# A change to a kernel

A Trainium2 kernel in raw Bass for eight cores. Each change is traced through the code before it is run; then its result is given, and at the end why.

## The inputs

From the reference program:

~~~python
D_MODEL = 2048
BATCH = 16
SEQ = 256
DEPTH = 1
DEC_BATCH = 8
DEC_SEQ = 1024
PAST_LEN = 512
GRID_W = 64
N_HEADS = 16
N_KV_HEADS = 4
HEAD_DIM = 128
ROPE_THETA = 10000.0
Q_BLOCK = 128
N_RET_HEADS = 8
RET_KEY_DIM = 128
RET_VAL_DIM = 256
RET_CHUNK = 128
D_FF = ((8 * D_MODEL // 3 + 255) // 256) * 256
EPS = 1e-6
ATTN_Q = N_HEADS * HEAD_DIM
ATTN_KV = N_KV_HEADS * HEAD_DIM
RET_QK = N_RET_HEADS * RET_KEY_DIM
RET_V = N_RET_HEADS * RET_VAL_DIM
IN_SPLITS = (ATTN_Q, ATTN_KV, ATTN_KV, RET_QK, RET_QK, RET_V, RET_V, D_MODEL, D_MODEL)
IN_OFFSETS = tuple(sum(IN_SPLITS[:i + 1]) for i in range(len(IN_SPLITS) - 1))
N_IN = sum(IN_SPLITS)
kernel_name = 'hybrid_gqa_retention_prefix_dit_step'
def setup_inputs(seed: int = 0) -> dict:
    key = jax.random.key(seed)
    ks = jax.random.split(key, 32)
    f32 = jnp.float32
    def nrm(k, shape, scale):
        return jax.random.normal(k, shape, f32) * scale
    base_decay = jnp.log(2.0 ** (5.0 + jnp.arange(N_RET_HEADS, dtype=f32)) - 1.0)
    return {
        'x_prompt': nrm(ks[0], (BATCH, SEQ, D_MODEL), 1.0),
        'x_sample': nrm(ks[1], (DEC_BATCH, DEC_SEQ, D_MODEL), 1.0),
        'cache_attn_k': nrm(ks[2], (DEC_BATCH, DEPTH, PAST_LEN, N_KV_HEADS, HEAD_DIM), 1.0),
        'cache_attn_v': nrm(ks[3], (DEC_BATCH, DEPTH, PAST_LEN, N_KV_HEADS, HEAD_DIM), 1.0),
        'state_ret_fwd': nrm(ks[4], (DEC_BATCH, DEPTH, N_RET_HEADS, RET_KEY_DIM, RET_VAL_DIM), 0.5),
        'state_ret_bwd': nrm(ks[5], (DEC_BATCH, DEPTH, N_RET_HEADS, RET_KEY_DIM, RET_VAL_DIM), 0.5),
        'c': nrm(ks[6], (DEC_BATCH, D_MODEL), 1.0),
        'c_ctx': nrm(ks[7], (D_MODEL,), 1.0),
        'norm_attn': 1.0 + nrm(ks[8], (DEPTH, D_MODEL), 0.01),
        'norm_ffn': 1.0 + nrm(ks[9], (DEPTH, D_MODEL), 0.01),
        'w_mod': nrm(ks[10], (DEPTH, D_MODEL, 6 * D_MODEL), 0.5 * D_MODEL ** -0.5),
        'b_mod': nrm(ks[11], (DEPTH, 6 * D_MODEL), 0.01),
        'w_in': nrm(ks[12], (DEPTH, D_MODEL, N_IN), D_MODEL ** -0.5),
        'q_norm': 1.0 + nrm(ks[13], (DEPTH, HEAD_DIM), 0.01),
        'k_norm': 1.0 + nrm(ks[14], (DEPTH, HEAD_DIM), 0.01),
        'ret_decay_fwd': base_decay[None, :] + nrm(ks[15], (DEPTH, N_RET_HEADS), 0.01),
        'ret_decay_bwd': base_decay[None, :] + nrm(ks[16], (DEPTH, N_RET_HEADS), 0.01),
        'ret_norm': 1.0 + nrm(ks[17], (DEPTH, RET_V), 0.01),
        'w_branch_attn': nrm(ks[18], (DEPTH, ATTN_Q, D_MODEL), ATTN_Q ** -0.5),
        'w_branch_ret': nrm(ks[19], (DEPTH, RET_V, D_MODEL), RET_V ** -0.5),
        'w_out': nrm(ks[20], (DEPTH, D_MODEL, D_MODEL), D_MODEL ** -0.5),
        'w_ffn_gate': nrm(ks[21], (DEPTH, D_MODEL, D_FF), D_MODEL ** -0.5),
        'w_ffn_up': nrm(ks[22], (DEPTH, D_MODEL, D_FF), D_MODEL ** -0.5),
        'w_ffn_down': nrm(ks[23], (DEPTH, D_FF, D_MODEL), D_FF ** -0.5),
        'final_norm': 1.0 + nrm(ks[24], (D_MODEL,), 0.01),
    }
~~~

## The kernel

This version passes the check below. Parts that the changes do not touch are left out, as marked.

~~~python
import itertools
import math
from contextlib import ExitStack
import numpy as np
import concourse.bass as bass
import concourse.mybir as mybir
from concourse.bass_utils import run_bass_kernel_spmd
F32 = mybir.dt.float32
BF16 = mybir.dt.bfloat16
I32 = mybir.dt.int32
AF = mybir.ActivationFunctionType
ALU = mybir.AluOpType
# ... lines 13 to 17 left out
NT = 12
# ... lines 19 to 26 left out
TILES = {
    "w_mod": [(0, 16, 256 * i, 256) for i in range(48)],
    "w_in": _w_in_tiles(),
# ... lines 30 to 36 left out
def win_idx(c0):
    if c0 < 3072:
        return 2 * (c0 // 512)
    return 12 + (c0 - 3072) // 256
def tile_offsets(name):
    offs, o = [], 0
    for (_, nk, _, nc_) in TILES[name]:
# ... lines 44 to 46 left out
def pack_weight(name, W):
    W = np.asarray(W, dtype=np.float32)
    if name == "w_in":
# ... lines 50 to 61 left out
class Plan:
    def __init__(self):
# ... lines 64 to 67 left out
        self.held = set()
        self.rot = 0
        self.nload = [0] * 11
# ... lines 71 to 74 left out
    def add(self, *item):
        self.items.append(item)
# ... lines 77 to 84 left out
    def pool(self, lst, v=1, a=0, hold=False):
        while lst[self.rot % len(lst)] in self.held:
            self.rot += 1
        i = lst[self.rot % len(lst)]
        self.rot += 1
        if hold:
            self.held.add(i)
        return self.bank(i, v, a)
    def load(self, name, idx, s=None):
# ... lines 94 to 96 left out
        ld = Load()
        self.nload[s] += 1
        ld.s, ld.val, ld.name, ld.idx, ld.after = s, 16 * self.nload[s], name, idx, self.slot_reader[s]
        ld.early = 0
        self.add("wload", ld)
        return ld
    def pair(self, name, i0, s0=None):
        return [self.load(name, i0 + i, None if s0 is None else s0 + i) for i in range(2)]
    def read(self, ld, u):
        self.slot_reader[ld.s] = u
    def read_early(self, ld):
        self.nearly += 1
        ld.early = self.nearly
        self.slot_reader[ld.s] = self.nearly
    def add_slot(self, s):
        self.wlist.insert(self.wrot, s)
def weave(main, main_total, fill, fill_total):
    want, got, alive = 0.0, 0.0, True
    for w in main:
        want += w / main_total * fill_total
        while alive and got < want:
            c = next(fill, None)
            if c is None:
                alive = False
            else:
                got += c
    if alive:
        for _ in fill:
            pass
ALLB = [0, 1, 2, 3, 4, 5, 6, 7]
NPT = 26
CHAIN_W = 7 * 1.4 + 4 * 0.8 + 3 * 0.8 + 6 * 3.5 + 3 * 1.0
def make_plan():
    P = Plan()
    modq = [c + 8 * i for c in range(8) for i in range(2)] + list(range(16, 48))
    P.mod = {}
    P.xtr = {}
    nstart = [0]
    def mod_step(u, s):
        cblk = modq.pop(0)
        ld = P.load("w_mod", cblk, s)
        P.add("mod", cblk, ld, u)
        P.read(ld, u)
        P.mod[cblk] = u
    def start_slot():
        n = nstart[0]
        nstart[0] += 1
        return (4, 5, 6, 0, 1)[n % 5] if n < 10 else (4, 5, 6)[n % 3]
    def x_trans(t):
        P.xtr[t] = (P.bank(6, 0, 1), P.bank(7, 1, 0))
        P.add("xtrans", t, *P.xtr[t])
    P.add("setup")
    for t in range(4):
        P.add("xload", t)
    P.add("xnorm", 0)
    for t in range(8):
        if t + 1 < 8:
            P.add("xnorm", t + 1)
        if t + 4 < 8:
            P.add("xload", t + 4)
        x_trans(t)
        mod_step(P.bank(t % 4), start_slot())
    kpair = P.pair("w_in", win_idx(2048), 7)
    P.add("tabs")
    KO = 6
    kuse = [None] * 8
    def mods_to(n):
        while 48 - len(modq) < n:
            mod_step(P.bank(6 + len(modq) % 2), start_slot())
    vpair = None
    mods_to(2)
    P.add("modulate", 0)
    for c in range(8):
        if c < 7:
            mods_to(2 * c + 4)
            P.add("modulate", c + 1)
        if c == 6:
            vpair = P.pair("w_in", win_idx(2560), 0)
            for t in range(8, 10):
                P.add("xload", t)
        for t in range(KO):
            if c == 0:
                kuse[t] = P.bank(t, 1, 1)
            P.add("pmm", kpair, t, kuse[t], 2 * c, 2)
    for t in range(KO):
        for ld in kpair:
            P.read(ld, kuse[t])
# ... lines 184 to 190 stand in the diff
            (P.kuse if role == "k" else P.quse[role])[t // 2] = u
            P.add("ztrans", i, t, u, role)
        for t in tiles:
            if t < pre:
                u = kuse[t]
            else:
                u = P.pool(banks, 1, 1, hold=True)
                for k0 in range(0, 16, step):
                    P.add("pmm", pair, t, u, k0, step)
                    if k0 + step < 16:
                        yield 0.216 * step
                    if k0 + 2 * step == 16 and scaled is not None and t % 2 == 1:
                        z_trans(scaled[0], scaled[1], P.pool(banks))
                        scaled = None
                        yield 0.45
                    if k0 + 2 * step == 16 and ready is not None and t % 2 == 0:
                        P.add("zrstd", ready[0] // 2)
                        rated = True
                P.held.discard(u.b)
                for ld in pair:
                    P.read(ld, u)
            if scaled is not None and t % 2 == 1:
                z_trans(scaled[0], scaled[1], P.pool(banks))
                scaled = None
            if ready is not None and t % 2 == 0:
                if not rated:
                    P.add("zrstd", ready[0] // 2)
                rated = False
                for a in range(2):
                    P.add("zscale", ready[0] + a, ready[1] + a, role)
                scaled, ready = ready, None
            i = nz[0]
            nz[0] += 1
            P.add("zfront", i, t, u, role)
            if t % 2 == 1:
# ... lines 226 to 232 stand in the diff
        yield 1.0
        for a in range(2):
            P.add("zscale", ready[0] + a, ready[1] + a, role)
        yield 1.0
        z_trans(ready[0], ready[1], P.pool(banks))
        yield 0.45
    P.rot = 6
    kg = proj_gen(kpair, range(8), "k", ALLB, pre=KO, step=16)
    P.vuse = {}
    def v_tile(t):
        onact = t % 2 == 0 or t >= 8
        u = P.pool(ALLB, 1 if t >= 8 or not onact else 0, 1 if onact else 0)
        P.vuse[t] = u
# ... lines 246 to 256 stand in the diff
                P.add("xnorm", tt)
                P.add("xload", tt + 2)
        if t == 3:
            for tt in (8, 9):
                x_trans(tt)
            mod_step(P.pool(ALLB), 4)
        if t == 4:
            for tt in (10, 11):
                P.add("xnorm", tt)
        if t == 6:
            for tt in (10, 11):
# ... lines 268 to 294 stand in the diff
    P.osn = {}
    def attn_gen():
        units = []
        for g in range(4):
            for hl in range(4):
                for qi in range(2):
                    ents = [("S", g, hl, qi, kt) for kt in list(range(8)) + list(range(12, 16))]
                    if qi == 0:
                        ents += [("P", g, hl, 0, j) for j in range(2)]
                    units.append(ents)
        steps = [e for ents in units for e in ents]
        suse = {}
        pt_reader = {}
        pvq, delayed = [], []
        nmm = [0]
        def emit_score(ix):
            kind, g, hl, qi, kt = steps[ix]
            suse[ix] = P.bank(ix % 3, 0, 1)
            P.score_last[g] = suse[ix]
            P.add("score", kind, g, hl, qi, kt, suse[ix])
        def quad_items(g, hl, blk, kts, ixs):
            un = nun[0]
            nun[0] += 1
            uses = [P.bank(3), P.bank(4)]
            P.ounit[un] = uses
            for i in range(4):
                for e, ix in enumerate(ixs):
                    yield ("mm", (uses[i // 2], i, e, len(ixs), ix % NPT, kts(i)[e], g, suse[ix]))
                if i % 2 == 1:
                    yield ("nrm", (un, i // 2, uses[i // 2]))
            for ix in ixs:
                pt_reader[ix % NPT] = uses[1]
            yield ("out", (un, 4 * g + hl, blk, uses))
        def run_item(kind, x):
            if kind == "mm":
                P.add("pv", *x)
                nmm[0] -= 1
            elif kind == "nrm":
                P.add("nrm", *x)
            else:
                delayed.append([3, x])
        def pop(n):
            while pvq and n > 0:
                kind, x = pvq.pop(0)
                run_item(kind, x)
                n -= kind == "mm"
            while pvq and pvq[0][0] != "mm":
                run_item(*pvq.pop(0))
        def tick():
            for d_ in delayed:
                d_[0] -= 1
            while delayed and delayed[0][0] <= 0:
                un, head, blk, uses = delayed.pop(0)[1]
                u = P.pool([5, 6, 7])
                P.osn[un] = u
                P.add("oout", un, head, blk, uses, u)
        emit_score(0)
        emit_score(1)
        ix = 0
        for ents in units:
            ne = len(ents)
            for e in range(ne):
                if ix + 2 < len(steps):
                    emit_score(ix + 2)
                P.add("exp", ix % NPT, suse[ix], pt_reader.get(ix % NPT))
                pop(-(-nmm[0] // (ne - e)))
                tick()
                ix += 1
                yield 1.0
            ixs = list(range(ix - ne, ix))
            g, hl, qi = ents[0][1:4]
            kts = list(range(8)) + list(range(12, 16))
            new = list(quad_items(g, hl, qi, lambda i: kts, ixs[0:12]))
            if qi == 0:
                new += list(quad_items(g, hl, 2, lambda i: [8 + 2 * (i // 2) + j for j in range(2)], ixs[12:14]))
            pvq.extend(new)
            nmm[0] = sum(1 for k_, _ in pvq if k_ == "mm")
        while pvq:
            pop(6)
            tick()
            yield 0.5
        while delayed:
            tick()
            yield 0.5
    P.vr = {}
    def v_gen(h, s, banks, step):
        ld = P.load("w_in", win_idx(5120 + 256 * h), s)
        for t in range(NT):
            onact = t % 2 == 0
            u = P.pool(banks, int(not onact), int(onact), hold=True)
            for k0 in range(0, 16, step):
                P.add("rvmm", ld, t, u, k0, step)
                if k0 + step < 16:
                    yield 0.109 * step
            P.held.discard(u.b)
            P.read(ld, u)
            P.vr[h, t] = (u, onact)
            P.add("rvout", h, t, u, onact)
            yield 0.109 * step
    def v01():
        P.add("decay", nz[0])
        for h in range(2):
            for x in v_gen(h, 2 + h, [5, 6, 7], 8):
                yield x
            if len(modq):
                mod_step(P.pool([5, 6, 7]), 4)
# ... lines 401 to 416 stand in the diff
    P.add("ret0", P.ounit[P.nunits - 1][1])
    RB = [0, 1, 5]
    nu = [nun[0]]
    nbo = [0]
    P.kr, P.qr, P.kz, P.sg = {}, {}, {}, {}
    P.ns = [0]
    P.sfb, P.sbb = {}, {}
    P.scs, P.head, P.oq = {}, {}, {}
    P.ont_reader = {}
    def bo_bank():
        i = (2, 3, 6)[nbo[0] % 3]
        nbo[0] += 1
        return P.bank(i)
    def rproj_gen(h):
        ld = P.load("w_in", win_idx(3072 + 256 * h))
        for nb in range(3):
            u = P.pool(RB, 0, 1)
            P.kr[h, nb] = u
            P.add("rk", h, nb, ld, u)
            yield 3.46
            u = P.pool(RB, 1, 1)
            P.qr[h, nb] = u
            P.add("rq", h, nb, ld, u)
            P.read(ld, u)
            yield 3.46
        if h == 0:
            P.add("build_dc")
        if h >= 2:
            for x in v_gen(h, None, RB, 16):
                yield x
        for c6 in range(2):
            u = P.pool(RB, 1, 1)
            P.kz[h, c6] = u
            P.add("kz", h, c6, u)
            yield 0.4
        ld = P.load("w_in", win_idx(7168 + 256 * h))
        for e in range(2):
            for nb in range(3):
                u = P.pool(RB, 0, 1)
                P.sg[h, e, nb] = u
                P.add("rg", h, e, nb, ld, u)
                P.read(ld, u)
                yield 3.46
    def rproj_time(h):
        return 12 * 3.46 + 0.8 + (20.9 if h >= 2 else 0.0)
    held_last = []
    def chain_gen(h):
        def umm(c, c2):
            u = P.bank((4, 7)[nu[0] % 2])
            nu[0] += 1
            P.add("umm", h, c, c2, u)
            return u
        def state_copies(c, c2):
            P.ns[0] += 2
            P.sfb[h, c], P.sbb[h, c2] = P.ns[0] - 1, P.ns[0]
            return P.ns[0]
        n0 = state_copies(0, 7)
        P.add("state0", h, n0)
        uprev = None
        for i in range(7):
            u = umm(i, 7 - i)
            before = P.ns[0] if i == 0 else nlast
            nlast = state_copies(i + 1, 6 - i)
            P.add("lstep", h, i, u, uprev, before)
            uprev = u
            yield 1.4
            if i == 2 and held_last:
                held_last.pop()()
                yield 0.8
            if i in (1, 2, 3, 4):
                s, j = (i - 1) // 2, (i - 1) % 2
                c0 = 8 + 2 * s
                if j == 0:
                    u = umm(c0, c0 + 1)
                    nsp = state_copies(c0 + 1, c0)
                    P.add("pstep0", h, s, u, nsp)
                    pfirst = u
                else:
                    u = umm(c0 + 1, c0)
                    P.add("pstep1", h, s, u, nsp, pfirst)
# ... lines 497 to 533 left out
    for _ in rproj_gen(0):
        pass
# ... lines 536 to 545 left out
    P.mTn, P.tbx = {}, {}
    P.ba, P.br = {}, {}
    P.op_last = None
# ... lines 549 to 552 left out
    def gate(kind, b, cg):
        ld = P.load("w_in", win_idx((9216 if kind == "a" else 11264) + 256 * cg))
# ... lines 555 to 560 left out
    P.gate = {}
# ... lines 562 to 575 left out
    def C_gen(b, late):
# ... lines 577 to 581 left out
        for kind, cg in order:
            for _ in (gate(kind, b, cg) if kind in "ar" else branch(kind, b, cg, 1 if late and cg == 1 else 0)):
# ... lines 584 to 586 left out
    P.sqn = {}
    nsq = [0]
    def out_proj(b):
        for n in range(4):
            ws = P.pair("w_out", 2 * n)
# ... lines 592 to 600 left out
        P.sqn[b] = nsq[0]
    P.h2tr = {}
    P.h2_reader = {}
# ... lines 604 to 620 left out
    def firstc(n):
        for _ in range(n):
            next(c0)
# ... lines 624 to 628 left out
    for _ in range(2):
        next(c0)
# ... lines 631 to 635 left out
    for v_ in c0:
        pass
    P.w9 = P.nload[9]
    P.add_slot(9)
    for b in range(3):
        if b > 0:
            tl = tail_steps(b - 1)
            next(tl)
            for v_ in C_gen(b, False):
                if v_ is not None and v_[1] >= 1:
                    next(tl, None)
# ... lines 647 to 655 left out
    P.merge_tb = ntb[0]
    P.add("load_bcf", P.op_last)
    P.add("load_bcg", 1, 2, ntb[0])
    P.hid = {}
    P.ysq = {}
    def ffn_up(b, tl):
        for ti in range(22):
# ... lines 663 to 673 left out
            if tl is not None and ti >= 1:
                next(tl, None)
# ... lines 676 to 710 left out
    P.w10 = P.nload[10]
    P.add_slot(10)
    for b in range(3):
        tl = None
        if b == 0:
            tl = tail_steps(2)
            next(tl)
# ... lines 718 to 728 left out
class NS:
    pass
# ... lines 731 to 753 left out
def pe_program(nc, T, S, P):
# ... lines 755 to 766 left out
    def xtrans(t, ua, ub):
# ... lines 768 to 770 left out
        for k8, u in enumerate((ua, ub)):
# ... lines 772 to 786 left out
    def pmm(pair, t, u, k0, n):
        if k0 == 0:
            bank_free(u)
        for k in range(k0, k0 + n):
            slot_full(pair[k // 8])
            h_ready(pe, S, t, k)
            ins = mm(pbk[u.b][:], lhsT=hT[:, k, t * 128:(t + 1) * 128], rhs=wv(pair[k // 8], 8, 512)[:, k % 8, :], start=k == 0, stop=k == 15)
        if k0 + n == 16:
            ins.then_inc(S.full[u.b], 1)
    def ztrans(i, t, u, role):
# ... lines 797 to 803 left out
    def vtile(pair, t, u, onact):
        pmm(pair, t, u, 0, 16)
# ... lines 806 to 889 left out
    def umm(h, c, c2, u):
        bank_free(u)
        for j, cc in enumerate((c, c2)):
# ... lines 893 to 972 left out
    def h2trans(b, t, ua, ub):
        pe.wait_ge(S.xnn, 4 * b + t + 1)
        for k8, u in enumerate((ua, ub)):
# ... lines 976 to 1023 left out
def act_program(nc, T, S, P):
# ... lines 1025 to 1075 left out
    def zfront(i, t, u, role):
# ... lines 1077 to 1086 left out
    def vtile(pair, t, u, onact):
# ... lines 1088 to 1208 left out
def dve_program(nc, T, S, P):
    dve = Seq(nc.vector)
    pbk, hT = T.pbk, T.hT
    step = Count()
# ... lines 1213 to 1226 left out
    def rsqrt(v, n, last):
        x_, h_, y_, u_ = v[:, 0:n], v[:, n:2 * n], v[:, 2 * n:3 * n], v[:, 3 * n:4 * n]
        TS(u_.bitcast(I32), x_.bitcast(I32), 1, None, ALU.arith_shift_right).then_inc(S.vstep, 1)
        k = step.up()
        TS(h_, x_, -0.5, None, ALU.mult).then_inc(S.vstep, 1)
        kh = step.up()
        dve.wait_ge(S.vstep, k)
        TS(y_.bitcast(I32), u_.bitcast(I32), -1.0, 1597463007.0, ALU.mult, ALU.add).then_inc(S.vstep, 1)
        k = step.up()
        for r in range(3):
            dve.wait_ge(S.vstep, k)
            TT(u_, y_, y_, ALU.mult).then_inc(S.vstep, 1)
            dve.wait_ge(S.vstep, step.up())
            TT(u_, u_, h_, ALU.mult).then_inc(S.vstep, 1)
            dve.wait_ge(S.vstep, step.up())
            ins = STT(y_, u_, 1.5, y_, ALU.add, ALU.mult)
            if r < 2 or last is None:
                ins.then_inc(S.vstep, 1)
                k = step.up()
# ... lines 1246 to 1300 left out
    def zfront(i, t, u, role):
        tab, ni = (T.ktab, 1) if role == "k" else (T.qtab, 0)
# ... lines 1303 to 1312 left out
        if t < 8:
            TT(u3, z3, tab[:, 0, t, :].unsqueeze(1).to_broadcast([128, 4, 128]), ALU.mult).then_inc(S.vstep, 1)
            step.up()
# ... lines 1316 to 1321 left out
            step.up()
# ... lines 1323 to 1325 left out
            step.up()
# ... lines 1327 to 1330 left out
    def zscale(i, t, role):
# ... lines 1332 to 1340 left out
        if role == "k" and t >= 8:
            dve.wait_ge(S.zsc, i + 1)
            TT(u3, u3, rv, ALU.mult).then_inc(S.kraw, 1)
    def ztrans(i, t, u, role):
        bank_full(u)
        dst = T.kT if role == "k" else T.qT[role % 2]
        if role == 0:
# ... lines 1348 to 1350 left out
    def vtile(pair, t, u, onact):
# ... lines 1352 to 1361 left out
    def nrm(un, j, u):
# ... lines 1363 to 1368 left out
        dve.wait_ge(S.vstep, step.up())
# ... lines 1370 to 1431 left out
    def stats(h, cp, u):
# ... lines 1433 to 1436 left out
        k = [step.up(), step.up()]
        for e2 in range(2):
            dve.wait_ge(S.vstep, k[e2])
            nc.vector.bn_aggr(out=T.mv[:, i, e2, :], in_=T.stt[:, i, e2, :]).then_inc(S.vstep, 1)
            ka = step.up()
        dve.wait_ge(S.vstep, ka)
        TS(T.nw[:, i, 0:2].unsqueeze(2), T.mv[:, i, :, 1:2], EPS, None, ALU.add).then_inc(S.vstep, 1)
        kstat[i] = step.up()
# ... lines 1445 to 1512 left out
    def row_rstd(ts, nsq):
# ... lines 1514 to 1516 left out
        dve.wait_ge(S.vstep, step.up())
        TS(T.nw4[:, 0:n], T.nw4[:, 0:n], 1.0 / D, EPS, ALU.mult, ALU.add).then_inc(S.vstep, 1)
        dve.wait_ge(S.vstep, step.up())
# ... lines 1520 to 1553 left out
    def y_out(b, ts):
        row_rstd(ts, P.ysq[b, 3, ts[-1]])
        dve.wait_ge(S.bcf_in, 16)
        for i, t in enumerate(ts):
# ... lines 1558 to 1605 left out
def sp_program(nc, T, S, P):
# ... lines 1607 to 1624 left out
    def zscale(i, t, role):
        if role == "k" and t >= 8:
            sp.wait_ge(S.kraw, nk.up())
            dma(out=T.nk_d[(t - 8) * 128:(t - 7) * 128, :], in_=T.ut[i % 4][:]).then_inc(S.nk_out[i % 4], 16)
    def vtile(pair, t, u, onact):
# ... lines 1630 to 1637 left out
    def ret0(last):
# ... lines 1639 to 1641 left out
        for i, d in enumerate((T.sf_d, T.sb_d)):
            dma(out=T.S32[:, i, :], in_=d[0, :, :]).then_inc(S.st_in[i], 16)
    def states_out(h, n, u0, u1):
        sp.wait_ge(S.states, n)
        if h + 1 < 8:
            for i, d in enumerate((T.sf_d, T.sb_d)):
                dma(out=T.S32[:, i, :], in_=d[h + 1, :, :]).then_inc(S.st_in[i], 16)
        for s, u in enumerate((u0, u1)):
            sp.wait_ge(S.vdone[u.b], u.vdone)
            for i, d in enumerate((T.nsf_d, T.nsb_d)):
# ... lines 1652 to 1667 left out
    def load_or0():
        pass
# ... lines 1670 to 1731 left out
def build():
    nc = bass.Bass("TRN2", target_bir_lowering=False)
    T, S = NS(), NS()
    def din(name, shape):
        return nc.dram_tensor(name, list(shape), F32, kind="ExternalInput").ap()
    def dout(name, shape):
        return nc.dram_tensor(name, list(shape), F32, kind="ExternalOutput").ap()
# ... lines 1739 to 1754 left out
    def weight(nm, idx):
        (_, nk, _, nc_) = TILES[nm][idx]
# ... lines 1757 to 1778 left out
    def at(name, off, shape, dt):
        assert off % 32 == 0 and BASE + off + size(shape, dt) <= END, (name, off)
        cnt[0] += 1
        return nc.alloc_sbuf_tensor_at(f"sb_{name}_{cnt[0]}", list(shape), dt, offset=BASE + off)
# ... lines 1783 to 1815 left out
    T.wsl += [r(f"wsl{4 + i}", kb, [128, 4096], BF16) for i, kb in enumerate((112, 43, 54, 74, 82, 108, 68))]
# ... lines 1817 to 1839 left out
    T.vr = [r(f"vr{i}", 54 + 6 * i, [128, NT, 256], BF16) for i in range(2)]
# ... lines 1841 to 1843 left out
    T.kzf = r("kzf", 76, [128, NT, 128], BF16)
    T.kzb = r("kzb", 79, [128, NT, 128], BF16)
    T.Sfb = r("Sfb", 82, [128, NT, 256], BF16)
    T.Sbb = r("Sbb", 88, [128, NT, 256], BF16)
# ... lines 1848 to 1887 left out
        P = make_plan()
        P.x_reader = {t: P.xtr[t - 2][1] for t in (2, 3, 4, 5, 6, 7, 10, 11)}
        P.ta_reader = {}
# ... lines 1891 to 1898 left out
        P.junk_reader = {(b, i): P.h2tr[b - 1, 2 + i][1] for b in (1, 2) for i in range(2)}
# ... lines 1900 to 1935 left out
def kernel(x_prompt, x_sample, cache_attn_k, cache_attn_v, state_ret_fwd, state_ret_bwd, c, c_ctx,
           norm_attn, norm_ffn, w_mod, b_mod, w_in, q_norm, k_norm, ret_decay_fwd, ret_decay_bwd,
# ... lines 1938 to 1943 left out
    shared = {
        "ctab": ctab, "rtab": rtab, "rope": rope, "fnr": f(final_norm),
        "qkn": f(np.concatenate([np.asarray(q_norm[0], np.float32), np.asarray(k_norm[0], np.float32)])),
        "w_mod": pack_weight("w_mod", w_mod[0]), "w_in": pack_weight("w_in", w_in[0]),
# ... lines 1948 to 1973 left out
    res = run_bass_kernel_spmd(nc, in_maps, core_ids=list(range(8)))
# ... lines 1975 to 1991 left out
~~~

## The check

Each version is built for the chip and then run in the instruction-level simulator with its race detector on. The run must end, and the outputs must be finite and agree with the reference within bounds. A version can fail by a data race, a semaphore race, a deadlock, NaN or inf, wrong values, a read of memory that it has not written, or a refusal by the build. The simulator fills memory that was never written with NaN and refuses most reads of bytes that still belong to an earlier tile.

## Change 1, to the kernel above

~~~diff
--- before.py
+++ after.py
@@ -184,7 +184,7 @@
     nz = [0]
     P.ztr = {}
     P.kuse, P.quse = {}, [{} for _ in range(4)]
-    def proj_gen(pair, tiles, role, banks, pre=0, mods=(), step=4):
+    def proj_gen(pair, tiles, role, banks, pre=0, mods=(), step=4, mslots=(4,)):
         ready, rated, scaled = None, False, None
         def z_trans(i, t, u):
             P.ztr[i // 2] = u
@@ -226,7 +226,7 @@
                 ready = (i - 1, t - 1)
             yield 0.216 * step
             if t in mods and len(modq):
-                mod_step(P.pool(banks), 4)
+                mod_step(P.pool(banks), mslots[mods.index(t) % len(mslots)])
                 yield 0.8
         yield 1.2
         P.add("zrstd", ready[0] // 2)
@@ -246,11 +246,8 @@
         P.add("vtile", vpair, t, u, onact)
         for ld in vpair:
             P.read(ld, u)
-    kdone = False
     for t in range(8):
-        for _ in range(3):
-            if not kdone and next(kg, "done") == "done":
-                kdone = True
+        next(kg)
         v_tile(t)
         if t == 1:
             for tt in (8, 9):
@@ -268,27 +265,40 @@
                 x_trans(tt)
             for k in range(16):
                 P.add("modulate_p", k)
-    for _ in kg:
-        pass
-    mod_step(P.pool(ALLB), 4)
-    P.q0first = P.nload[2]
     q0pair = P.pair("w_in", win_idx(0), 2)
     P.add("cache", P.slot_reader[5])
+    next(kg)
+    next(kg)
+    mod_step(P.pool(ALLB), 6)
     kg2 = proj_gen(kpair, range(8, 12), "k", ALLB, step=16)
+    qpairs = [None, None, None, None]
     for t in range(8, 12):
+        v_tile(t)
+        if t == 8:
+            next(kg)
+        if t == 9:
+            next(kg, None)
+            next(kg, None)
         next(kg2, None)
-        v_tile(t)
-    for _ in kg2:
-        pass
+    qpairs[1] = P.pair("w_in", win_idx(512), 0)
     mod_step(P.pool(ALLB), 4)
     P.ckuse = {}
-    q0 = proj_gen(q0pair, range(NT), 0, ALLB, mods=(1, 3, 5, 7, 9, 11), step=16)
-    for n_, _ in enumerate(q0):
+    q0banks = list(ALLB)
+    q0 = proj_gen(q0pair, range(NT), 0, q0banks, mods=(1, 3, 5, 7, 9, 11), step=16, mslots=(7, 8, 4))
+    next(kg2)
+    next(q0)
+    next(kg2)
+    next(q0)
+    next(kg2)
+    next(q0)
+    next(kg2)
+    for n_ in range(3, 18):
+        next(q0)
         if n_ in (8, 10, 12, 14):
             c = (n_ - 8) // 2
             P.ckuse[c] = P.pool(ALLB)
             P.add("cktrans", c, P.ckuse[c])
-    qpairs = [None, P.pair("w_in", win_idx(512), 0), None, None]
+    q0banks[:] = [5, 6, 7]
     nun = [0]
     P.score_last = {}
     P.ounit = {}
@@ -401,16 +411,22 @@
                 yield 0.8
     P.add("rtab")
     attn = attn_gen()
+    for _ in range(3):
+        for _ in range(2):
+            next(attn)
+        next(q0)
+    next(q0)
+    qpairs[2] = P.pair("w_in", win_idx(1024), 2)
     for g in range(4):
+        if g == 1:
+            qpairs[3] = P.pair("w_in", win_idx(1536), 0)
         if g < 3:
             fill = proj_gen(qpairs[g + 1], range(NT), g + 1, [5, 6, 7], mods=(0, 1, 3, 5, 6, 8, 10), step=4)
             ft = 12 * 3.46 + 6 * 0.45 + 7 * 0.8 + 3.2
-            n = 96 if g == 0 else 104
+            n = 90 if g == 0 else 104
             weave(itertools.islice(attn, n), n, fill, ft)
         else:
             weave(attn, 104 + 8, v01(), 2 * 20.9 + 1.6)
-        if g < 2:
-            qpairs[g + 2] = P.pair("w_in", win_idx(512 * (g + 2)), 2 - 2 * (g % 2))
     assert not modq
     P.nunits = nun[0]
     P.nzall = nz[0]
~~~

### Trace

1. Hunks in order.
- `proj_gen` gains `mslots=(4,)`, used in `mod_step(P.pool(banks), mslots[mods.index(t) % len(mslots)])`: weight slots.
- The K loop takes one `next(kg)` per V tile; `kdone` goes.
- The `kg` drain and `P.q0first` go; `q0pair` and `cache` move up; one `mod_step` moves from slot 4 to 6; `kg` and `kg2` tails interleave with V tiles and Q tiles; `qpairs[1]` is loaded earlier; q0 mods use slots 7, 8, 4.
- `q0banks[:] = [5, 6, 7]`; the q0 tail runs between attention steps; `qpairs[2]` and `qpairs[3]` are loaded at new points; `n` goes from 96 to 90.

2. Yields of `proj_gen` with `step=16`. The inner loop has only k0=0. `k0 + step < 16` is false, and `k0 + 2 * step == 16` is false (32). So each tile yields once (`yield 0.216 * step`), plus once for a mod. The tail yields 1.2, 1.0, 1.0, 0.45: zrstd after the first, zscale after the second, z_trans after the third.

3. `kg`: 8 + 4 = 12 yields. Eight in the V loop cover tiles 0 to 7. Two more reach 1.2, then zrstd of pair 3. At t=8 zscale 6 and 7 are emitted; at t=9 z_trans of pair 3, and then `next(kg, None)` meets the end. No plain `next` raises, and nothing is lost.

4. `kg2`: 4 + 4 = 8 yields. The loop takes four (tiles 8 to 11). The four plain calls emit nothing, zrstd 5, zscale 10 and 11, z_trans pair 5. The generator is left at its last yield, after which no statement follows. Complete.

5. `q0`: 12 tiles + 6 mods + 4 = 22 yields. Three calls sit between `kg2` calls (tile 0, tile 1, mod at t=1), fifteen in `range(3, 18)`, three in the attention prologue, then one: 22. Call 18 ends with the mod of t=11. Calls 19 to 22 are the tail. The `ckuse` test at 8, 10, 12, 14 follows the same q0 yields as the old enumerate.

6. Mod count: 16 used by `mods_to(16)`, one at t=3, two after, six in q0, 21 in the fills, two in `v01`: 48. `assert not modq` holds. For t = 1, 3, 5, 7, 9, 11 the slots are 7, 8, 4, 7, 8, 4. The fills use the one-entry default, index 0.

7. Could a mod load into slot 7 overwrite `kpair`? The first such load is q0 call 3, after kg2 tile 11. `P.read(ld, u)` in kg2 has set `slot_reader[7]`, and `load` copies it into `ld.after`. The load orders behind that matmul use.

8. Other slots. `qpairs[1]` in 0 and 1 follows `v_tile(11)`, whose `P.read` names vpair. `qpairs[2]` in 2 and 3 follows all q0 tiles. `qpairs[3]` at g=1 follows the complete first fill, since `weave` drains it. `v01` takes 2 and 3 after the g=1 fill. Each load comes later in the plan than its reader, so these loads add no backward edge.

9. Is slot 6, 7 or 8 under another buffer now? `kb` gives slot 6 at 54 to 62, slot 7 at 74 to 82, slot 8 at 82 to 90. Printed aliases are `vr` (54 to 66), `kzf`, `kzb`, `Sfb` and `Sbb`, all for retention, and weight slot 10 (68 to 76), added only for the FFN. `vr` is first written in `v01`, after evacuation of later PE matmuls; the Trainium skill's TensorE page states that MATMULs complete in program order, so those earlier mod readers have ended. Any attention buffer first written from a later PE result is covered likewise. The remaining region lines are left out; a buffer already written and live there cannot be ruled out.

10. `cache` with `P.slot_reader[5]`: moved earlier, but slot 5 was last taken by `start_slot`; mods afterwards name 4, 6, 7 and 8. The guard keeps its meaning. Its destination extent is left out.

11. The z ring. kg2 holds zfront 8 to 11; q0 starts at 12. The new order is zfront 12, zrstd 5, zfront 13, zscale 10 and 11, mod, z_trans pair 5, zfront 14. Previously zscale 10 and 11 preceded zfront 12. Does zfront 12 or 13 overwrite pair 5? The printed ring is `T.ut[i % 4]`: 12 and 13 take slots 0 and 1, while 10 and 11 hold 2 and 3. Slots 0 and 1 held 8 and 9, transposed at kg2 tile 11. zfront 14 and 15 come after z_trans of 10 and 11. Numbers per kind stay monotone, so `S.zsc >= i + 1` counts as before.

12. Would a square-sum or rstd buffer of only one pair break that order? Its declaration and the waits of `zfront` and `zrstd` are left out. If it were one pair deep, zfront 12 would meet unused data of pair 5. The printed code shows depth four only. This stays the open risk.

13. K output: `zscale` for k with t >= 8 raises `S.kraw`, and SP copies from `T.ut[i % 4]` in the same plan order. The copies of 8 and 9 are emitted before zfront 12 and 13; those of 10 and 11 before zfront 14 and 15. The waits on `nk_out` inside zfront are left out.

14. Banks. With `step=16` hold and discard have no yield between them. During the prologue scores use `ix % 3`, banks 0 to 2, and quads use 3 and 4. `q0banks` is mutated in place, so the tail's `P.pool(banks)` draws from 5, 6, 7. Every new `P.pool` is followed at once by its use, keeping the order of `P.bank` equal to that of the plan.

15. Does a score read `qT[0]` before the tail writes tiles 10 and 11? Six attention calls emit scores 0 to 7, all kind S with qi 0, on the first query block. z_trans of q0's pair is call 22, straight after. Prompt entries stand at indices 12 and 13, emitted later. Tiles 0 to 9 were transposed inside the tile loop. The K pair 10 and 11 was transposed before q0 call 4.

16. Attention count: 6 + 90 = 96, as before, so the later 104 + 104 + rest stay aligned. `emit_score` and `nun` keep their sequence; no quad exists in the first six steps, as unit 0 has 14.

17. Removed name: `P.q0first` has no reader in any printed line. Other programs are left out, so a reader there would end the build; no printed line shows one. No instruction or operand form is new.

18. Weighing: generator counts, slots, banks and score dependencies close. The unresolved points are the pair statistics under zfront 12 before zrstd 5, and live aliases of slots 7 and 8. The riskiest new access is the mod load into slot 7 behind `kpair`, closed by `ld.after = self.slot_reader[s]`. The forecast is a pass, with a race as the likeliest alternative.

Verdict before the run: it passes the check (chance of passing: 66 in 100).

### Result

The version deadlocked.

~~~text
DeadlockException: Deadlock detected!
simulate(): machine quiescent with 5 timeline(s) still parked — deadlock:
  Core 0: DVE waits for PE, PE waits for DVE.
  Core 0: DVE is stuck at I-25582 (EventSemaphore, just before kernel.py:1238): psum_full5 (Sem105) is 1 and must be >= 2. PE I-1181 (Matmult, kernel.py:818) would add 1, but comes 9 instructions after I-1172, where PE is stuck; 218 more instructions would add to it.
  Core 0: PE is stuck at I-1172 (EventSemaphore, just before kernel.py:818): psum_read_dve5 (Sem113) is 0 and must be >= 1. DVE I-25583 (TensorCopy, kernel.py:1238) would add 1, but comes 1 instruction after I-25582, where DVE is stuck; 143 more instructions would add to it.
  Core 0: ACT is stuck at I-22491 (EventSemaphore, just before kernel.py:1044): z_sum (Sem156) is 5 and must be >= 6. DVE I-25592 (TensorReduce, kernel.py:1346) would add 1, but comes 10 instructions after I-25582, where DVE is stuck; 54 more instructions would add to it.
  Core 0: SP is stuck at I-31973 (EventSemaphore, just before kernel.py:1648): psum_read_dve5 (Sem113) is 0 and must be >= 3. DVE I-25583 (TensorCopy, kernel.py:1238) would add 1, but comes 1 instruction after I-25582, where DVE is stuck; 143 more instructions would add to it.
  Core 0: PL is stuck at I-31188 (EventSemaphore, just before kernel.py:1611): psum_full4 (Sem104) is 2 and must be >= 4. PE I-1349 (Matmult, kernel.py:801) would add 1, but comes 177 instructions after I-1172, where PE is stuck; 184 more instructions would add to it.
~~~

## Trying a fix

DVE waits for `psum_full5` 2 (it is 1); PE, 9 instructions before that increment, waits for `psum_read_dve5` 1. ACT's `z_sum` of 5 means zfront 0 to 4 are done. Bank 5's first use is `kuse[5]`, read by zfront 5. From `P.rot = 6`, one `next(kg)` per V tile gives: V0 6, V1 7, V2 0, z_trans 1, V3 2, mod 3, V4 4. Call 6 then emits `z_trans` on bank 5 before zfront 5. PE needs zfront 5's read, while DVE waits for that transpose first. Three calls per tile had emitted zfront 5 before the second V tile; the single `next(kg)` exposed this. Unread preloaded banks must stay out of `pool`. Holding all six until their zfront is planned keeps the new schedule, unlike extra `next(kg)` calls.

~~~diff
--- before.py
+++ after.py
@@ -223,4 +223,6 @@
             nz[0] += 1
             P.add("zfront", i, t, u, role)
+            if t < pre:
+                P.held.discard(u.b)
             if t % 2 == 1:
                 ready = (i - 1, t - 1)
@@ -238,4 +240,5 @@
         yield 0.45
     P.rot = 6
+    P.held.update(range(KO))
     kg = proj_gen(kpair, range(8), "k", ALLB, pre=KO, step=16)
     P.vuse = {}
~~~

Call 6 now skips bank 5 and transposes on bank 6, last used by the already planned `x_trans(9)`; zfront 5 then releases bank 5. Banks 6 and 7 are never held, so `pool` ends, and all six holds are gone after tile 5. Later rotation shifts by one, with readers still planned before reuse. Generator counts do not move. The remaining risk is a fault that the deadlock hid: zfront 12 before zrstd 5, or live bytes under slots 6, 7 and 8. Chance of passing: 70 in 100.

The patched version passed the check.

The run confirms the cause and both additions (three lines): with bank 5 out of reach until tile 5's `zfront` is in the plan, the program ends with right outputs (the patched version was not run on a chip). The patch cures the fault and adds no order beyond that. Only one draw moves past a bank held for the preload, the rotation after it shifts by one, and every part of the change stays. That banks 6 and 7 are never held is true only while the preload holds last. Later tiles draw with `hold=True` from banks that include them; `pool` still ends there, since other banks in its list are free. No other printed place needs mending.

## Why change 1 failed

`P.pool` knows that a bank is taken only through `P.held`; semaphores then make the next use wait for the earlier readers. That wait is sure to end if those readers stand earlier in the plan and no other wait there needs something later in the plan. It never ends if such a reader stands, on its own engine, behind work that needs the next use, as `zfront` 5 stood behind the transpose's read on DVE. The rule is in the code. Before the change no hold was needed: `pool` had reached only bank 0 when the last preloaded tile got its `zfront`. A chip would hang too: the Trainium skill's hang page lists unsatisfiable semaphore waits as a cause (not run).

The trace in hindsight. Step 14 stopped short at this sentence: "Every new `P.pool` is followed at once by its use, keeping the order of `P.bank` equal to that of the plan." It asked whether hold and discard enclose a yield and looked at the banks of attention, but never ran the rotation through the V loop. The sentence speaks of the fills and says nothing of the reads: the step assumed that a bank handed out by `pool` had its earlier reader already in the plan. Eight pool draws from `P.rot = 6` would have shown the clash.

Step 3 counted the yields of `kg` correctly but not what lies between them: at odd t from 3 on, `z_trans` precedes `zfront`. Step 18 then states outright that the banks close, which is false.

The doubt of step 12, zfront 12 before zrstd 5, is no fault on this evidence: the patched version keeps that order. It also keeps the mod loads into slots 6, 7 and 8, so the doubt about live aliases of slots 7 and 8 came to nothing too. The mod count of 48 and the 22 yields of q0 are right.

To carry over. When a change slows the draining of banks that were assigned directly, outside the rotating pool, run the pool's counter by hand through the new interleaving. Check that each bank's earlier reader enters the plan before the bank is handed out again, or at least that nothing ahead of that reader on its engine needs the new use.
